# A change to a kernel

A Trainium2 kernel in Tile. Each change is traced through the code before it is run; then its result is given, and at the end why.

## The inputs

From the reference program:

~~~python
D_MODEL = 2048
BATCH = 1
SEQ = 512
DEPTH = 2
N_MIXERS = 2
N_ATTN_LAYERS = (DEPTH + 1) // 2
N_RWKV_LAYERS = DEPTH // 2
N_VRES_LAYERS = max(N_RWKV_LAYERS - 1, 0)
DA_HEAD_DIM = 128
DA_VALUE_DIM = 2 * DA_HEAD_DIM
DA_HEADS = D_MODEL // DA_VALUE_DIM
DA_WIDTH = DA_HEADS * DA_VALUE_DIM
DA_IN_COLS = 4 * DA_WIDTH
ROPE_THETA = 10000.0
Q_BLOCK = 128
RW_HEAD_DIM = 64
RW_HEADS = D_MODEL // RW_HEAD_DIM
RW_WIDTH = RW_HEADS * RW_HEAD_DIM
DECAY_RANK = max(32, int(round(1.8 * D_MODEL ** 0.5 / 32)) * 32)
ICLR_RANK = max(32, int(round(1.8 * D_MODEL ** 0.5 / 32)) * 32)
VRES_RANK = max(32, int(round(1.3 * D_MODEL ** 0.5 / 32)) * 32)
RW_IN_COLS = 4 * RW_WIDTH + DECAY_RANK + ICLR_RANK
RW_SPLITS = [RW_WIDTH, 2 * RW_WIDTH, 3 * RW_WIDTH, 4 * RW_WIDTH, 4 * RW_WIDTH + DECAY_RANK]
GN_EPS = 64e-5
NORM_EPS = 1e-6
kernel_name = "hybrid_diffattn_rwkv7_interleaved"
F32 = jnp.float32
~~~

The reference program's inputs, by name, type and shape:

~~~text
x: float32 [1, 512, 2048]
positions: int32 [1, 512]
norm_w: float32 [2, 2048]
da_w_in: float32 [1, 2048, 8192]
da_q_gain: float32 [1, 128]
da_k_gain: float32 [1, 128]
da_lam_q1: float32 [1, 128]
da_lam_k1: float32 [1, 128]
da_lam_q2: float32 [1, 128]
da_lam_k2: float32 [1, 128]
da_subln_w: float32 [1, 256]
da_w_out: float32 [1, 2048, 2048]
rw_w_in: float32 [1, 2048, 8384]
rw_mu: float32 [1, 8384]
rw_w0: float32 [1, 2048]
rw_decay_up: float32 [1, 96, 2048]
rw_a0: float32 [1, 2048]
rw_iclr_up: float32 [1, 96, 2048]
rw_k_k: float32 [1, 2048]
rw_k_a: float32 [1, 2048]
rw_r_k: float32 [1, 32, 64]
rw_gn_w: float32 [1, 2048]
rw_gn_b: float32 [1, 2048]
rw_w_out: float32 [1, 2048, 2048]
rw_vres_down: float32 [0, 2048, 64]
rw_vres_mu: float32 [0, 64]
rw_v0: float32 [0, 2048]
rw_vres_up: float32 [0, 64, 2048]
~~~

## The kernel

This version passes the check below. Parts that the changes do not touch are left out, as marked.

~~~python
import math
from contextlib import ExitStack
import numpy as np
import concourse.bacc as _bacc
import concourse.bass as bass
import concourse.tile as tile
from concourse import mybir
from concourse._compat import with_exitstack
from concourse.bass_utils import run_bass_kernel_spmd
from concourse.masks import make_identity
F32 = mybir.dt.float32
F32R = mybir.dt.float32r
# ... lines 13 to 19 left out
P = 128
D = 2048
T = 512
KT = D // P
NT = T // P
NH = 8
# ... lines 26 to 45 left out
    y = sh[:].bitcast(F32)
    for i in range(3):
        nc.vector.tensor_mul(t[:], y, y)
        nc.vector.scalar_tensor_tensor(t[:], t[:], -0.5, v, ALU.mult, ALU.mult)
        o = out if i == 2 else y
        nc.vector.scalar_tensor_tensor(o, t[:], 1.5, y, ALU.add, ALU.mult)
def load_w(g, raw, block, k0, ks, queue=None):
    with g.tc.issue_after(g.last) if g.last and not queue else ExitStack():
        ld = (queue or g.nc.sync).dma_start(out=raw[:, ks, :], in_=block[:, k0 + ks.start : k0 + ks.stop, :])
    g.last = ld.ins if g.last and not queue else g.last
    return ld.ins
class Halves:
    def __init__(self, parts, n):
        self.parts, self.n = parts, n
    def __getitem__(self, at):
        return self.parts[at[1] // self.n][at[0], at[1] % self.n, at[2]]
@urgent
def split_w(g, block, kg, cols, k0, raw=None):
    nc = g.nc
    held = raw is not None and block is not None
    if raw is None:
        raw = g.wraw.tile([P, kg, cols], F32, name="wraw", tag="wraw")
        load_w(g, raw, block, k0, slice(0, kg))
    n = kg // 2
    his, los = [], []
    for k in range(0, kg, n):
        hi = g.wh.tile([P, n, cols], F32R, name="wh", tag="wh")
        lo = g.wl.tile([P, n, cols], F32R, name="wl", tag="wl")
        with ExitStack() as after:
            if held and k0 + k < 4:
                for ins in g.made[k0 + k - 1] if k0 + k else [g.made_prm]:
                    after.enter_context(g.tc.issue_after(ins))
            nc.scalar.copy(hi[:], raw[:, k : k + n])
            g.split = nc.vector.tensor_sub(lo[:], raw[:, k : k + n], hi[:].bitcast(F32)).ins
        his.append(hi)
        los.append(lo)
    return Halves(his, n), Halves(los, n)
def mm3(nc, out, aH, aL, bH, bL, start, stop, g=None, skip=False):
    for a, b, s, e in ((aH, bH, start, False), (aH, bL, False, False), (aL, bH, False, stop)):
        m = nc.tensor.matmul(out, a, b, start=s, stop=e, skip_group_check=skip)
        if g:
# ... lines 87 to 94 stand in the diff
            self.wait = next(self.steps, None)
        if g.state and g.later:
            with g.tc.issue_after(g.state.ins):
                g.later.pop(0)()
        g.state = None
        if self.wait is None:
            g.chains.remove(self)
    def finish(self, g):
        while self.wait is not None:
            with g.tc.issue_after(g.m.ins):
                self.step(g)
class Solve:
    def __init__(self, g, steps):
        self.steps = steps
        g.solve = self
        self.step(g)
    def step(self, g, m=None):
        g.at = m
        with g.tc.high_priority(offset=SOLVE):
            self.wait = next(self.steps, None)
        if self.wait is None:
            g.solve = None
    def finish(self, g):
        while self.wait is not None:
# ... lines 119 to 124 stand in the diff
            g.solve.step(g, m)
# ... lines 126 to 132 stand in the diff
    nc = g.nc
    pts = [g.pp.tile([P, 512], F32, name="pp", tag="pp") if t < npp else
           g.ps.tile([P, 512], F32, name="pt", tag="pb", bufs=2) for t in range(NT)]
    KG = 1024 // cols
    m = None
    for k0 in range(0, KT, KG):
        raw, fine = g.first.pop(0) if g.first else (None, False)
        if fine:
            more(1, None)
        wh, wl = split_w(g, block, KG, cols, k0, raw)
        slow = more and late and k0 + KG == KT
        by_k = fine or slow or 0 < k0 < KT - KG
        order = [(k, t) for k in range(KG) for t in range(NT)] if by_k else \
                [(k, t) for t in range(NT) for k in range(KG)]
        for i, (k, t) in enumerate(order):
            if more and (fine and i % 2 == 0 or i in (0, 2, 4)):
                more(1 + i // 2 if fine else k0 + (k + 1 + i % 4 // 2 if slow else KG + i // 2), m)
            kk = k0 + k
            s = slice(t * P, (t + 1) * P)
            m = mm3(nc, pts[t][:, :cols], aH[kk][:, s], aL[kk][:, s], wh[:, k, :], wl[:, k, :],
                    kk == 0, kk == KT - 1, g)
    return pts
def fetch_rows(g, pieces, queue, tag="junk", bufs=2):
    t = g.tmpc.tile([P, P], F32, name="prow", tag=tag, bufs=bufs)
    for r0, n, ap in pieces:
        queue.dma_start(out=t[r0 : r0 + n, :], in_=ap)
    return t
def load_rows(g, pieces, rows, queue=None, t=None, o=None):
    nc = g.nc
    t = t or fetch_rows(g, pieces, queue)
    ps = g.ps.tile([P, 512], F32, name="prp", tag="pa", bufs=2)
    nc.tensor.transpose(ps[:, :rows], t[:rows, :], g.ident[:rows, :rows])
    o = o or g.const.tile([P, rows], F32, name=f"prm{pieces[0][2].tensor.name}")
    g.made_prm = nc.vector.tensor_copy(o[:], ps[:, :rows]).ins
    return o
def rope_tables(g, aps):
    nc = g.nc
    c, tmp = g.lc, g.tmpc
    pos_i = tmp.tile([P, NT], I32, name="pos_i")
    nc.sync.dma_start(out=pos_i[:], in_=aps["positions"].rearrange("o (t p) -> (o p) t", p=P),)
    pos = tmp.tile([P, NT], F32, name="pos")
# ... lines 174 to 180 left out
    MAGIC = 12582912.0
    nc.vector.tensor_scalar(n[:], ang[:], 1.0 / (2 * math.pi), MAGIC, ALU.mult, ALU.add)
    nc.vector.tensor_scalar(n[:], n[:], MAGIC, None, ALU.subtract)
    rest = 2 * math.pi
    for bits in (4, 12, 20, None):
        part = rest if bits is None else math.floor(rest * 2 ** (bits - 2)) / 2 ** (bits - 2)
        rest -= part
        nc.vector.scalar_tensor_tensor(ang[:], n[:], -part, ang[:], ALU.mult, ALU.add)
    nc.vector.tensor_scalar(ang[:], ang[:], math.pi, -math.pi, ALU.min, ALU.max)
    sn = tmp.tile([P, NT, 64], F32, name="sn")
    cs = tmp.tile([P, NT, 64], F32, name="cs")
    nc.scalar.activation(sn[:], ang[:], AF.Sin)
    nc.scalar.activation(cs[:], ang[:], AF.Sin, scale=0.5)
    nc.vector.tensor_mul(cs[:], cs[:], cs[:])
    nc.vector.tensor_scalar(cs[:], cs[:], -2.0, 1.0, ALU.mult, ALU.add)
    g.C = c.tile([P, NT, 2, P], F32, name="ropeC")
    g.S = c.tile([P, NT, 2, P], F32, name="ropeS")
    for i, nm in enumerate(("da_q_gain", "da_k_gain")):
        gn = tmp.tile([P, P], F32, name="gain" + nm)
        nc.sync.dma_start(out=gn[:], in_=aps[nm][0].partition_broadcast(P))
        for t in range(NT):
            nc.vector.tensor_mul(g.C[:, t, i, 0:64], cs[:, t, :], gn[:, 0:64])
            nc.vector.tensor_mul(g.C[:, t, i, 64:128], cs[:, t, :], gn[:, 64:128])
            nc.vector.scalar_tensor_tensor(g.S[:, t, i, 0:64], sn[:, t, :], -1.0, gn[:, 64:128],
                                           ALU.mult, ALU.mult)
            nc.vector.tensor_mul(g.S[:, t, i, 64:128], sn[:, t, :], gn[:, 0:64])
def lambda_full(g, aps):
    nc = g.nc
    e = []
    for i in (1, 2):
        a = g.tmpc.tile([P, P], F32, name=f"lq{i}")
        b = g.tmpc.tile([P, P], F32, name=f"lk{i}")
        nc.sync.dma_start(out=a[:], in_=aps[f"da_lam_q{i}"][0].partition_broadcast(P))
        nc.sync.dma_start(out=b[:], in_=aps[f"da_lam_k{i}"][0].partition_broadcast(P))
        nc.vector.tensor_mul(a[:], a[:], b[:])
        s = g.tmpc.tile([P, 1], F32, name=f"ls{i}")
        nc.vector.reduce_sum(s[:], a[:], AX.X)
        nc.scalar.activation(s[:], s[:], AF.Exp)
        e.append(s)
    g.neglam = g.const.tile([P, 1], F32, name="neglam")
# ... lines 221 to 228 stand in the diff
def rope(g, q, t):
    nc, t1 = g.nc, q.t1s[t]
    t2 = g.work.tile([P, 512], F32, name="t2", tag="p1", bufs=1)
    for c in range(4):
        cs = slice(c * P, (c + 1) * P)
        nc.scalar.activation(t2[:, cs], t1[:, cs], AF.Square, scale=g.rstd0[:, t : t + 1],
                             accum_out=q.ss[:, t, c : c + 1])
    t1v = t1[:].rearrange("p (a b c) -> p a b c", a=2, b=2)
    t2v = t2[:].rearrange("p (a b c) -> p a b c", a=2, b=2)
    def tab(x, lo, hi):
        return x[:, t, :, None, lo:hi].to_broadcast([P, 2, 2, hi - lo])
    nc.vector.tensor_mul(t2v[:, :, :, 0:64], t1v[:, :, :, 64:128], tab(g.S, 0, 64))
    nc.vector.tensor_mul(t2v[:, :, :, 64:128], t1v[:, :, :, 0:64], tab(g.S, 64, 128))
    nc.vector.tensor_mul(t1v, t1v, tab(g.C, 0, P))
    nc.vector.tensor_add(t1[:], t1[:], t2[:])
def norm_qk(g, q):
    nc, ss, rr = g.nc, q.ss, q.rr
    nc.vector.tensor_scalar(ss[:], ss[:], 1.0 / P, EPS, ALU.mult, ALU.add)
    rsqrt(g, rr[:].rearrange("p t c -> p (t c)"), ss[:].rearrange("p t c -> p (t c)"), 4 * NT, "r16")
    nc.vector.tensor_mul(rr[:], rr[:], g.rstd0[:, :, None].to_broadcast([P, NT, 4]))
    nc.vector.tensor_scalar(q.sq[:], rr[:, :, 0:2], P ** -0.5, None, ALU.mult)
    for t in range(NT):
        for c in (2, 3):
            cs = slice(c * P, (c + 1) * P)
            nc.scalar.activation(q.t1s[t][:, cs], q.t1s[t][:, cs], AF.Copy, scale=rr[:, t, c : c + 1])
def head_qk(g, qk):
    q = QK(g)
    for t in range(NT):
        with g.tc.high_priority(offset=AHEAD):
            g.nc.scalar.copy(q.t1s[t][:], qk[t][:])
    for t in range(NT):
        rope(g, q, t)
    norm_qk(g, q)
    return q
def head_qkT(g):
    w = g.work
    return (w.tile([P, 4, T], F32R, name="qkT", tag="qkT", bufs=1),
            w.tile([P, 4, T], F32R, name="qkL", tag="qkL", bufs=1))
def keys(g, q, qkT, gap):
    for t in range(NT):
        turn_qk(g, q.t1s, *qkT, t)
        yield gap
def turn_qk(g, t1s, qkT, qkL, t):
    nc = g.nc
    pt = g.ps.tile([P, 512], F32, name="pt", tag="pb")
    for c in range(4):
        nc.tensor.transpose(pt[:, c * P : (c + 1) * P], t1s[t][:, c * P : (c + 1) * P], g.ident[:])
    ts = slice(t * P, (t + 1) * P)
    pv = pt[:].rearrange("p (c q) -> p c q", c=4)
    nc.scalar.copy(qkT[:, :, ts], pv)
    nc.vector.tensor_sub(qkL[:, :, ts], pv, qkT[:, :, ts].bitcast(F32))
class VG:
    def __init__(self, g):
        self.V = g.work.tile([P, NT, 256], F32R, name="V", tag="V", bufs=1)
        self.VL = g.work.tile([P, NT, 256], F32R, name="VL", tag="VL", bufs=1)
        self.G = g.work.tile([P, NT, 256], F32, name="G", tag="G", bufs=1)
    def convert(self, g, t, vg):
        nc, w, V, VL, G = g.nc, g.work, self.V, self.VL, self.G
# ... lines 287 to 292 left out
def attention(g, h, qkT, qkL, sq, vg, gap, rows=None, yT=None):
    nc, w = g.nc, g.work
    V, VL, G = vg.V, vg.VL, vg.G
    blocks = [Ctx() for _ in range(NT)]
    def scores(t):
# ... lines 298 to 302 left out
        for c in range(2):
            s = g.ps.tile([P, 512], F32, name="sc", tag="pa", bufs=2)
            ts = slice(t * P, (t + 1) * P)
            mm3(nc, s[:, :N], qkT[:, c, ts], qkL[:, c, ts], qkT[:, 2 + c, 0:N], qkL[:, 2 + c, 0:N], True, True)
# ... lines 307 to 321 left out
    def turn(t):
# ... lines 323 to 326 left out
        b.at = w.tile([P, 512], F32R, name="at", tag="at", bufs=1)
        b.al = w.tile([P, 512], F32R, name="al", tag="al", bufs=1)
        nc.scalar.copy(b.at[:, :N], pt[:, :N])
        nc.vector.tensor_sub(b.al[:, :N], pt[:, :N], b.at[:, :N].bitcast(F32))
    def weigh(t):
        b = blocks[t]
        o = g.ps.tile([P, 512], F32, name="o", tag="pc")
        for i in range(t + 1):
            bs = slice(i * P, (i + 1) * P)
            mm3(nc, o[:, :256], b.at[:, bs], b.al[:, bs], V[:, i, :], VL[:, i, :], i == 0, i == t)
# ... lines 337 to 343 left out
    def turn_y(t):
# ... lines 345 to 348 left out
        to = yT[:, :, ts] if yT is not None else w.tile([P, 2, P], F32, name="yT", tag="yT", bufs=1)
        for c in range(2):
            nc.scalar.activation(to[:, c, :], pt[:, c * P : (c + 1) * P], AF.Copy, scale=g.subw[:, c : c + 1])
        if yT is None:
# ... lines 353 to 366 left out
    if yT is not None:
# ... lines 368 to 378 left out
class Feed:
    def __init__(self, g, src, n, home):
        self.g, self.src, self.n, self.home, self.raw, self.rows = g, src, n, home, [], []
        self.load(6)
        self.split(4)
# ... lines 384 to 393 left out
class Tokens:
    def __init__(self, parts):
        self.parts = parts
    def __getitem__(self, at):
        return self.parts[at[1]][at[0], at[2]]
class Rows:
    def __init__(self, pairs, i):
        self.pairs, self.i = pairs, i
    def __getitem__(self, k):
        return self.pairs[k][self.i]
KP = 8
# ... lines 405 to 407 left out
class Seven:
    def __init__(self, g, aps):
        self.g, self.made = g, 0
        self.win = aps["da_w_in"]
        tags = [t for t in LOW for _ in range(LOW[t])]
        n = len(GROUPS)
        self.S = {nm: [g.low.tile([P, 2, 2, 256], F32R, name=nm, tag=t, bufs=LOW[t]) for t in tags[n * i : n * i + n]]
                  for i, nm in enumerate(("S1", "S2", "S4"))}
        self.T = g.work.tile([P, KP, 512], F32, name="T", tag="T", bufs=1)
    def banks(self):
        g = self.g
        self.B, self.A = [[g.pp.tile([P, 512], F32, name="pp", tag="pp") for _ in range(2)] for _ in range(2)]
        self.U, self.W = [[g.const.tile([P, 512], F32, name="u", tag=f"dd{i}{x}") for x in "HL"] for i in range(2)]
    def forms(self, n, _):
# ... lines 422 to 427 left out
        with self.g.tc.high_priority(offset=0):
            self.form_sums(i)
    def form_sums(self, i):
# ... lines 431 to 433 left out
        tops, lows = [g.work.tile([P, 2, 512], F32, name="form", tag=("V", "VL", "G", "qkL")[(2 * i + x) % 3], bufs=1)
                      for x in range(2)]
        for o, kb in ((tops, k0), (lows, KP + k0)):
# ... lines 437 to 459 left out
    @property
    def ahead(self):
        return self.g.tc.high_priority(offset=AHEAD)
    def raw(self, n, k0, half, h):
        with self.ahead:
            raw = self.g.wraw.tile([P, n, 512], F32, name="wraw", tag="wraw")[:]
        self.fetch(raw, k0, half, h)
        return [raw]
    def prime(self, h):
        for k, n in GROUPS:
            self.fetch(self.T[:, k : k + n], KP + k, QH, h)
    def split(self, raws):
        g, out = self.g, []
        with self.ahead:
            for raw in raws:
                for k in range(raw.shape[1]):
                    hi = g.wh.tile([P, 512], F32R, name="wh", tag="wh")
                    lo = g.wl.tile([P, 512], F32R, name="wl", tag="wl")
                    g.nc.scalar.copy(hi[:], raw[:, k])
                    g.nc.vector.tensor_sub(lo[:], raw[:, k], hi[:].bitcast(F32))
                    out.append((hi, lo))
        return out
    def rows(self, k0, half):
        return lambda k, t: [x[k0 + k][:, half * 256 + t * P : half * 256 + t * P + P] for x in (self.g.hH, self.g.hL)]
    def form(self, nm):
        return lambda k, t: [self.S[nm][k // 2][:, k % 2, i, t * P : t * P + P] for i in range(2)]
    def product(self, out, lhs, raw, then=None, first=True, end=True):
        for k, n in GROUPS:
            raws = raw(k, n)
            for i, w in enumerate(self.split(raws)):
                for t in range(2):
                    mm3(self.g.nc, out[t][:], *lhs(k + i, t), w[0][:], w[1][:], first and k + i == 0,
                        end and k + i == KP - 1, self.g, True)
            if then:
                then(k, n, raws)
    def copy(self, out, ps):
        with self.g.tc.high_priority(offset=SCAN):
            for o, x in zip(out, ps):
                self.g.nc.scalar.copy(o[:], x[:])
    def take(self, out, x, y, op=ALU.add):
# ... lines 500 to 517 stand in the diff
            def then(k, n, raws):
                self.fetch(T[:, k : k + n], k0 + k, half, h, True)
            return then
        def renew(k, n, raws):
# ... lines 522 to 530 stand in the diff
            return held[-1]
        def widen(k, n, raws):
            for i, x in enumerate(raws):
                self.fetch(x, k + i, QH, h, True)
        P1 = self.rows(0, 1), tile_of, grow(0, VH)
        P2 = self.rows(0, 0), keep, widen
        P3 = self.rows(KP, 0), lambda k, n: self.raw(n, KP + k, VH, h)
        P4 = self.form("S2"), tile_of, grow(KP, VH)
        P5 = self.rows(KP, 1), tile_of, renew
        P6 = self.form("S1"), lambda k, n: held[k // 2]
        P7 = self.form("S4"), tile_of, grow(0, QH)
        sub = ALU.subtract
# ... lines 543 to 549 stand in the diff
            self.copy(U, B)
            self.product(B, *P7)
# ... lines 552 to 557 stand in the diff
            self.take(W, W, A)
            self.product(A, *P6)
            self.take(q01, q01, B, sub)
            self.take(W, W, B)
            self.product(B, *P5)
            qkT = scores()
            late = (W, B)
# ... lines 565 to 570 stand in the diff
            self.product(A, *P4, first=False)
            self.copy(W, B)
            self.product(B, *P6)
            self.take(q01, q01, A, sub)
            self.take(W, W, A)
            self.product(A, *P5)
            qkT = scores()
# ... lines 578 to 584 stand in the diff
        with g.tc.high_priority(offset=AHEAD if h == NH - 1 else 0):
            for t, x in ((2, W[0]), (3, W[1]), (0, U[0]), (1, U[1])):
                vg.convert(g, t, x)
        self.A, self.B = B, A
        return qkT + (q.sq, vg)
NS = 6
KG = 2
PLACES = {"11": (0, 0), "12": (0, 1), "21": (1, 0), "22": (1, 1)}
def sum_forms(g, src, i, rows, homes):
    nc = g.nc
    for r, k0 in zip(rows, (i * KG, NS + i * KG)):
        nc.gpsimd.dma_start(out=r, in_=src[k0 * P : (k0 + KG) * P, :].rearrange("(k p) t -> p k t", p=P))
    (a, b), (c, d) = [(r[:, :, 0:256], r[:, :, 256:512]) for r in rows]
    out = {}
    for nm, o, x, y, op in (("S1", d, b, d, ALU.subtract), ("S3", b, a, b, ALU.subtract),
                            ("S2", d, d, a, ALU.subtract), ("S4", c, c, d, ALU.add)):
        with g.tc.issue_after(g.rowsplit):
            nc.vector.tensor_tensor(out=o, in0=x, in1=y, op=op)
        tags = homes[i][nm]
        n = KG if len(tags) < 2 * KG else 1
        if len(tags) == 1:
            pool, t, m = tags[0]
            both = pool.tile([P, 2, n, 256], F32R, name="f" + nm, tag=t, bufs=m)
            at = [both[:, 0], both[:, 1]]
        else:
            at = [x[0].tile([P, n, 256], F32R, name="f" + nm, tag=x[1], bufs=x[2])[:] if type(x) is tuple else x
                  for x in tags]
        out[nm] = []
        for x in range(KG // n):
            hi, lo, v = at[2 * x], at[2 * x + 1], o[:, x * n : (x + 1) * n]
            nc.scalar.copy(hi, v)
            nc.vector.tensor_sub(lo, v, hi.bitcast(F32))
            out[nm] += [(hi[:, k], lo[:, k]) for k in range(n)]
    return out
def add_w(g, raw, w, k0, c):
    g.nc.gpsimd.dma_start(out=raw, in_=w[c // 512, :, k0 : k0 + KG, :], accum_op=ALU.add)
def seven(g, w, load, rows, sums, c1, c2, acc, Ts, banks, done, begin=None):
    nc = g.nc
    def products(out, lhs, wt, first, end):
        for k in range(KG):
            for t in range(2):
                aH, aL = lhs(k, t)
                mm3(nc, out[t][:], aH, aL, wt[0][:, k, :], wt[1][:, k, :], first and k == 0, end and k == KG - 1,
# ... lines 628 to 630 left out
    def prod(out, i, form, raw, first=False, end=False):
# ... lines 632 to 637 left out
        products(out, lhs, wt, first, end)
    def plain(i, c, *outs):
        k0 = 2 * NS + i * KG
        wt = split_w(g, None, KG, 512, 0, load(k0, c))
        for out, t0, first, end in outs:
            products(out, block(k0, t0), wt, first, end)
    def take(nm, ps, op=ALU.add):
        with g.tc.high_priority(offset=SCAN):
            for t in range(2):
                nc.vector.tensor_tensor(out=acc[nm][t], in0=acc[nm][t], in1=ps[t][:], op=op)
    N = NS // KG
    last = N - 1
    X, y, z = banks(0), banks(1), banks(2)
    for i in range(N):
        load_w(g, Ts[i], w[c1 // 512], i * KG, slice(0, KG))
        prod(X, i, "11", Ts[i], i == 0, i == last)
# ... lines 654 to 663 left out
    for i in range(N):
        prod(y, i, "S1", Ts[i], i == 0, i == last)
# ... lines 666 to 668 left out
    for i in range(N):
        prod(X, i, "S2", Ts[i], end=i == last)
# ... lines 671 to 682 left out
    for i in range(N):
        prod(X, i, "S3", b22[i], end=i == last)
# ... lines 685 to 687 left out
    for i in range(N):
        if i == last and begin:
            begin(g.m)
        prod(z, i, "22", Ts[i], i == 0, i == last)
    take("21", z)
    done("21")
def loader(g, w, homes):
    homes = list(homes)
    def load(k0, c):
        homes.append(homes.pop(0))
        pool, tag, bufs = homes[-1]
        raw = pool.tile([P, KG, 512], F32, name="wraw", tag=tag, bufs=bufs)
# ... lines 700 to 706 left out
def layer0(g, aps):
# ... lines 708 to 710 left out
    with ExitStack() as cx:
# ... lines 712 to 716 left out
        def load_x(xt, cs, at):
            with tc.issue_after(g.last) if g.last else ExitStack():
                g.last = nc.sync.dma_start(
                    out=xt[:, :, at], in_=aps["x"][0, :, cs].rearrange("(t p) c -> p t c", p=P)).ins
        def load_first(k0, ks, queue=None):
            return load_w(g, g.first[k0 // 2][0], aps["da_w_in"][0, 0], k0, ks, queue)
        warm = g.ps.tile([P, 512], F32, name="warm", tag="pa", bufs=2)
        def warm_up(n, m=None):
            for _ in range(n):
# ... lines 726 to 728 left out
        with tc.high_priority(offset=AHEAD):
            xs += [xp.tile([P, NT, 512], F32, name=f"x{cb}") for cb in range(4)]
            g.first += [(g.wraw.tile([P, 2, 512], F32, name="wraw", tag="wraw"), i == 0) for i in range(3)]
            at = lambda k, n: (xs[k // 4], slice(k * P, (k + n) * P), slice(k % 4 * P, (k % 4 + n) * P))
            load_x(*at(0, 1))
            warmed = warm_up(5)
            g.prm_a = load_rows(g, [(0, 32, aps["norm_w"].rearrange("l (k p) -> (l k) p", p=P))], 32, nc.scalar)
            first = load_first(0, slice(0, 1), nc.scalar)
            on = g.const.tile([P, 1], F32, name="on")
            nc.vector.memset(on[:], 0.0)
            g.on = on
            with tc.issue_after(first):
                nc.scalar.copy(on[:], on[:])
            load_x(*at(1, 1))
            load_first(0, slice(1, 2))
            load_x(*at(2, 1))
            load_first(2, slice(0, 2))
            load_x(*at(3, 1))
            load_x(*at(4, 2))
            load_first(4, slice(0, 2))
            for k in range(6, KT, 2):
                load_x(*at(k, 2))
        g.last = None
        g.hH, g.hL, g.made = [], [], []
        def more(n, m):
            for k in range(len(g.hH), min(n, KT)):
                ps = g.ps.tile([P, 512], F32, name="xT", tag="pa", bufs=2)
                cb, c0 = k // 4, k % 4 * P
                for t in range(NT):
                    with tc.issue_after(m.ins if m else warmed):
                        last = nc.tensor.transpose(ps[:, t * P : (t + 1) * P], xs[cb][:, t, c0 : c0 + P], g.ident[:])
                if k == 0:
                    warm_up(7, last.ins)
                with tc.high_priority(offset=AHEAD):
                    g.made.append(make_h(g, ps, k))
        qk0 = unit_tok(g, g.hH, g.hL, aps["da_w_in"][0, 0], 512, more=more)
        sc = g.tmpc.tile([P, NT, 4], F32, name="ssc")
        for cb in range(4):
            for t in range(NT):
                junk = xp.tile([P, 512], F32, name="junkx", tag="junkx")
                with tc.issue_after(g.made[min(4 * cb + 4 + t, KT - 1)][0]):
                    nc.scalar.activation(junk[:], xs[cb][:, t, :], AF.Square, accum_out=sc[:, t, cb : cb + 1])
        nc.vector.reduce_sum(ss[:], sc[:], AX.X)
        nc.vector.tensor_scalar(ss[:], ss[:], 1.0 / D, EPS, ALU.mult, ALU.add)
        g.rstd0 = g.const.tile([P, NT], F32, name="rstd0")
        g.hrstd0 = g.const.tile([P, NT], F32, name="hrstd0")
        rsqrt(g, g.rstd0[:], ss[:], NT, "r4")
        nc.vector.tensor_scalar(g.hrstd0[:], g.rstd0[:], 0.5, None, ALU.mult)
        with tc.issue_after(g.made[9][0]), tc.issue_after(g.made[9][1]):
            rope_tables(g, aps)
            lambda_full(g, aps)
        g.subw = g.lc.tile([P, 2], F32, name="subw")
        nc.sync.dma_start(out=g.subw[:], in_=aps["da_subln_w"][0].rearrange("(c p) -> p c", p=P))
        with tc.issue_after(g.made[9][1]):
            nc.vector.tensor_scalar(g.subw[:], g.subw[:], 1.0 - LAMBDA_INIT, None, ALU.mult)
        g.mask = g.lc.tile([P, T], BF16, name="mask")
        nc.gpsimd.memset(g.mask[:], 0.0)
        nc.gpsimd.affine_select(out=g.mask[:], in_=g.mask[:], compare_op=ALU.is_ge, fill=NEG,
                                base=(NT - 1) * P, pattern=[[-1, T]], channel_multiplier=1)
    with ExitStack() as cx:
        g.work = cx.enter_context(tc.tile_pool(name="work", bufs=2))
        u = Seven(g, aps)
        q, qkT = head_qk(g, qk0), head_qkT(g)
        Chain(g, keys(g, q, qkT, 20), 112)
        vg = unit_tok(g, g.hH, g.hL, aps["da_w_in"][0, 1], 512, more=u.forms, late=False)
        for c in list(g.chains):
            c.finish(g)
        out = VG(g)
        for t in range(NT):
            out.convert(g, t, vg[t])
        before = qkT + (q.sq, out)
        g.tmpc = g.work
        Chain(g, rwkv_consts(g, aps))
# ... lines 802 to 808 stand in the diff
                    Tt[:, k % 4])
        rows = feed.rows
        ch = Chain(g, attention(g, NH - 1, *before, 22, rows, Tt[:, 4:6]), 12)
        def all_rows(n, m):
            feed(n, m)
            if n >= KT - 1:
                ch.finish(g)
        yH, yL = Rows(rows, 0), Rows(rows, 1)
        g.ssx = g.const.tile([P, NT, 4], F32, name="ssx")
        g.hH, g.hL, xs = [], [], []
        def new_x(cb):
            w = g.work
            if cb < 2:
                xq = w.tile([P, NT, 512], F32, name="xq", tag=("qkT", "qkL")[cb], bufs=1)
            elif cb == 2:
                xq = Tokens([w.tile([P, 512], F32, name="xq", tag="t1", bufs=4) for _ in range(NT)])
            else:
                both = [w.tile([P, 2, 512], F32, name="xq", tag=t, bufs=1) for t in ("VL", "V")]
                xq = Tokens([x[:, i] for x in both for i in range(2)])
            for t in range(NT):
                nc.sync.dma_start(out=xq[:, t, :], in_=aps["x"][0, t * P : (t + 1) * P, cb * 512 : cb * 512 + 512])
            xs.append(xq)
            return xq
        def store_x(cb, t):
            xr = xs[cb][:, t, :]
            junk = g.ps.tile([P, 512], F32, name="junkx", tag="pb")
            with tc.high_priority(offset=SCAN if cb > 1 else 0):
                nc.scalar.activation(junk[:], xr, AF.Square, accum_out=g.ssx[:, t, cb : cb + 1])
            nc.scalar.dma_start(out=g.xd[t * P : (t + 1) * P, cb * 512 : cb * 512 + 512], in_=xr)
        sums = []
        one = lambda *tags: [(g.const if t[:2] == "dd" else g.low if t in LOW else g.work, t, LOW.get(t, 1))
                             for t in tags]
        homes = ({"S1": one("dd0H", "dd0L"), "S2": one("BKT"), "S4": one("BKT"), "S3": one("VS")},
                 {"S1": one("VS"), "S2": one("AR"), "S4": one("AR"), "S3": one("AR")},
                 {"S1": one("BK"), "S2": one("LT"), "S4": one("dd1H", "dd1L"), "S3": one("p0", "p1")})
        def all_sums(n, _):
            if n >= 4 * len(sums) + 2 and len(sums) < NS // KG:
                sums.append(sum_forms(g, g.yd, len(sums), [Tt[:, 2 * i : 2 * i + 2] for i in range(2)], homes))
        for cb in range(2):
            pts = unit_tok(g, yH, yL, aps["da_w_out"][cb], 512, more=(all_rows, all_sums)[cb],
                           late=cb == 0)
# ... lines 850 to 859 left out
        def banks(i):
            if i < 2:
                return [g.pp.tile([P, 512], F32, name="pp", tag="pp") for _ in range(2)]
            return [g.ps.tile([P, 512], F32, name="z", tag="pa", bufs=2) for _ in range(2)]
        load = loader(g, aps["da_w_out"], ((g.wraw, "wraw", 3), (g.work, "G", 1), (g.wraw, "wraw", 3),
                                              (g.wraw, "wraw", 3)))
        rs = g.work.tile([P, NT], F32, name="rs1", tag="al", bufs=1)
        ss = g.work.tile([P, NT], F32, name="ss1", tag="yT", bufs=1)
# ... lines 868 to 888 left out
        def half_h(k, half, m, bank=(g.ps, "pa", 2)):
            ps = bank[0].tile([P, 512], F32, name="xT", tag=bank[1], bufs=bank[2])
            for i in range(2):
                xq, c0 = xs[(k + i) // 4], (k + i) % 4 * P
                for t in range(2):
                    tt, at = 2 * half + t, (2 * i + t) * P
                    if c0 == 0 and half:
                        scale((k + i) // 4, tt)
                    with tc.issue_after(m.ins) if m else ExitStack():
                        nc.tensor.transpose(ps[:, at : at + P], xq[:, tt, c0 : c0 + P], g.ident[:])
# ... lines 899 to 920 left out
        for i, (k, half) in enumerate(turns):
# ... lines 922 to 935 left out
        for i in range(2):
            m = shift_mix(g, pts[i], RK, g.mut[:, i : i + 1], g.omut[:, i : i + 1], "t1", 4)
# ... lines 938 to 941 left out
def make_h(g, ps, col, k=None, half=None):
# ... lines 943 to 946 left out
    s = slice(0, T) if half is None else slice(256 * half, 256 * half + 256)
    hh, hl = [x[-1 if k is None else k][:, s] for x in (g.hH, g.hL)]
# ... lines 949 to 952 left out
def split_act(g, src, pool, tag):
    nc = g.nc
    hh = pool.tile(list(src.shape), F32R, name="sH" + tag, tag=tag + "H", bufs=1)
    hl = pool.tile(list(src.shape), F32R, name="sL" + tag, tag=tag + "L", bufs=1)
# ... lines 957 to 959 left out
def unit_chan(g, block, cols, step=P, more=None, behind=(), pts=None):
    nc = g.nc
    n = cols // step
    pts = pts or [g.pp.tile([P, 512], F32, name="pp", tag="pp") for _ in range(n)]
    KG = 8 if cols == P else 4
    m = None
    for k0 in range(0, KT, KG):
        wh, wl = split_w(g, block, KG, cols, k0)
        for k, c in [(k, c) for k in range(KG) for c in range(n)]:
            s = slice(c * step, (c + 1) * step)
            kk = k0 + k
            if more and c == 0:
                more(kk + 2, m)
            m = mm3(nc, pts[c][:step, :], wh[:, k, s], wl[:, k, s], g.hH[kk][:], g.hL[kk][:],
                    kk == 0, kk == KT - 1, g)
            for at, follow in behind:
                if 3 * kk + 3 == at:
# ... lines 977 to 979 left out
def shift_mix(g, ps, rows, mu, omu, tag, bufs=2):
    nc, w = g.nc, g.work
# ... lines 982 to 992 left out
def rwkv_consts(g, aps):
# ... lines 994 to 997 left out
    pbs = [(16 * i, 16, r16(r)) for i, r in enumerate(rows)]
# ... lines 999 to 1022 left out
    for nm, first, second in (("bk_s0", "hkk", "hka"), ("bk_b0", "hkk", "omka"),
                              ("bk_s1", "hka", "hkk"), ("bk_b1", "omka", "hkk")):
        o = c.tile([P, 16], F32, name="prm_" + nm)
        nc.vector.tensor_copy(o[:C], g.prm[first][:C])
# ... lines 1027 to 1029 left out
def rwkv_masks(g):
# ... lines 1031 to 1047 left out
    bones = g.work.tile([P, P], F32, name="bones", tag="X", bufs=1)
# ... lines 1049 to 1063 left out
def soon(g, pieces=None):
    pieces = g.soon if pieces is None else pieces
    while pieces:
        pieces.pop(0)()
def stage1(g, j, k, up):
    nc, w = g.nc, g.work
# ... lines 1070 to 1073 left out
    for i, nm in enumerate(("hw0", "ha0")):
# ... lines 1075 to 1100 left out
    def queries():
        soon(g)
        nc.vector.tensor_mul(p.f[:], p.f[:], k[:])
        nc.vector.scalar_tensor_tensor(p.AR[:, :, 0, :], ch(k[:]), col("nkk"), p.E[:, :, 0:C], ALU.mult, ALU.mult)
        nc.vector.tensor_mul(l[:], ch(k[:]), l[:])
        g.soon.append(scales)
# ... lines 1107 to 1110 left out
    def keys():
        soon(g)
        nc.vector.tensor_mul(p.BK[:], p.BK[:], l[:, :, None, :].to_broadcast([P, NC_, 2, C]))
        k2 = w.tile([P, T], F32, name="k2", tag="thg", bufs=1)
        nc.scalar.activation(k2[:], k[:], AF.Square, scale=col("kk"))
        p.k2 = split_act(g, k2[:], w, "x")
        nc.vector.tensor_add(p.gam[:, 0 : NC_ - 1], m[:, 0 : NC_ - 1], m[:, 1:NC_])
        nc.scalar.activation(p.gam[:, 0 : NC_ - 1], p.gam[:, 0 : NC_ - 1], AF.Exp)
    g.later += [decays, queries, keys]
# ... lines 1120 to 1129 left out
def gram(g, j, p):
    nc, w, BK = g.nc, g.work, p.BK
    p.G = w.tile([P, NC_, 2, 2, C], F32, name="G1", tag="G1", bufs=2)
    halves = []
    for c0, tag in ((0, "pb"), (4, "pc")):
        gp = [g.ps.tile([P, 512], F32, name="gp", tag=tag, bufs=2) for _ in range(2)]
# ... lines 1136 to 1141 left out
    with g.tc.high_priority(offset=AHEAD):
# ... lines 1143 to 1156 left out
def norms(g, j, p, m):
    nc, w = g.nc, g.work
# ... lines 1159 to 1189 left out
def behind(g, ins, m=None):
    m = m or g.at
# ... lines 1192 to 1194 left out
def t_solve(g, j, p):
    nc, w = g.nc, g.work
# ... lines 1197 to 1234 left out
def t_first(g, j, p):
    nc, w = g.nc, g.work
# ... lines 1237 to 1239 left out
    N = NC_ * HALF
# ... lines 1241 to 1244 left out
    for _, _, _, hi in BLOCKS:
        nc.scalar.copy(p.X[hi], px[hi, :N].rearrange("p (c s) -> p c s", c=NC_))
    for h, b0, _, _ in BLOCKS:
        r_ = slice(b0, b0 + C)
        nc.scalar.copy(p.G[r_, :, 0, h, :], p.AR[r_, :, 0, :])
def t_second(g, j, p):
    nc, TT, px = g.nc, g.TT[j % 2], p.px
    N = NC_ * HALF
# ... lines 1253 to 1256 left out
    for h, b0, lo, _ in BLOCKS:
        nc.scalar.copy(TT[lo, :, h, HALF:C], px[lo, N:].rearrange("p (c s) -> p c s", c=NC_))
GAP_X, GAP_T = 19, 8
def stage_v(g, j, p, vps):
    nc, w = g.nc, g.work
# ... lines 1262 to 1269 left out
def turn_values(g, p):
    nc, w, v = g.nc, g.work, p.v
# ... lines 1272 to 1279 left out
def gate(g, j, gps, tag="v"):
    nc, w = g.nc, g.work
# ... lines 1282 to 1286 left out
def gated(g, j, p, gt, last=False):
    assert p.done
    g.nc.vector.tensor_mul(gt[:], gt[:], p.y[:])
    if last:
# ... lines 1291 to 1293 left out
def chain(g, j, p, delay, gap, gap_s, others=(), whole=False):
    def steps():
# ... lines 1296 to 1301 left out
    p.chain = Chain(g, steps(), delay)
    return p.chain
def scan_pair(g, j, p, gap, gap_s, others):
    nc, w, VS = g.nc, g.work, p.VS
# ... lines 1306 to 1346 left out
    with g.tc.high_priority(offset=AHEAD):
        normal(g, p)
def outputs(g, j, p):
    nc = g.nc
    p.Y = [g.ps.tile([P, 512], F32, name="Y", tag="pc", bufs=2) for _ in range(2)]
    place = lambda h, c: p.Y[h][c % 2 * C : c % 2 * C + C, c // 2 * C : c // 2 * C + C]
    for c in range(NC_):
        for h, _ in HEADS:
# ... lines 1355 to 1360 left out
def centre(g, p):
    nc, w, Y = g.nc, g.work, p.Y
# ... lines 1363 to 1369 left out
def normal(g, p):
    nc, w, yc = g.nc, g.work, p.yc
# ... lines 1372 to 1392 left out
def layer1(g, aps):
    nc, tc = g.nc, g.tc
    with ExitStack() as cx:
        g.lc = cx.enter_context(tc.tile_pool(name="lc1", bufs=1))
        g.work = cx.enter_context(tc.tile_pool(name="work1", bufs=2))
        rwkv_masks(g)
        w = g.work
        g.ys = [w.tile([P, T], F32, name="y", tag="y", bufs=4) for _ in range(4)]
# ... lines 1401 to 1425 left out
        for j in range(D // P):
# ... lines 1427 to 1457 left out
            def finished(m, i=j - LAG):
                with tc.issue_after(m.ins):
                    gated(g, i, pairs[i], held)
                g.ys.extend((held, pairs[i].y))
            if j:
                gps = proj(3, j - 1, behind=[(36, finished)] if j >= LAG else ())
                held = gate(g, j - 1, gps, None)
# ... lines 1465 to 1467 left out
        gts = [held, gate(g, j, proj(3, j), "E")]
# ... lines 1469 to 1491 left out
        def all_sums(n, _):
            if n >= 4 * len(sums) + 2 and len(sums) < NS // KG:
                if sums:
                    both = w.tile([P, 2, KG, 512], F32, name="frow", tag="G1", bufs=2)
                    frow = [both[:, i] for i in range(2)]
                else:
                    frow = [g.low.tile([P, KG, 512], F32, name="frow", tag=t, bufs=1)[:] for t in ("LT", "BK")]
                sums.append(sum_forms(g, g.yd2, len(sums), frow, homes))
        yH, yL = Rows(rows, 0), Rows(rows, 1)
        for cb in range(2):
            cs = slice(cb * 512, (cb + 1) * 512)
            pts = unit_tok(g, yH, yL, aps["rw_w_out"][cb], 512, 2, more=(all_rows, all_sums)[cb],
                           late=cb == 0)
            for t in range(NT):
                if not cb:
                    xr = w.tile([P, 512], F32, name="xr1", tag=("r", "k", "th0", "th1")[t], bufs=1)
                elif t % 2 == 0:
                    xr = wide = g.low.tile([P, 2, 512], F32, name="xr1", tag="AR", bufs=3)
                xr = wide[:, t % 2, :] if cb else xr
                nc.sync.dma_start(out=xr[:], in_=g.xd[t * P : (t + 1) * P, cs])
                nc.vector.tensor_add(xr[:], xr[:], pts[t][:])
                nc.scalar.dma_start(out=aps["out"][t * P : (t + 1) * P, cs], in_=xr[:])
        acc = {}
        for nm in ("11", "21", "22", "12"):
            t, c = PLACES[nm]
            a = g.low.tile([P, 2, 512], F32, name="acc", tag="AR", bufs=3)
            nc.sync.dma_start(out=a[:], in_=g.xd[t * 256 : t * 256 + 256, 1024 + c * 512 : 1536 + c * 512].rearrange(
                "(t p) c -> p t c", p=P))
            acc[nm] = [a[:, i, :] for i in range(2)]
        def done(nm):
            t, c = PLACES[nm]
            for i, a in enumerate(acc[nm]):
                r0 = (2 * t + i) * P
                nc.scalar.dma_start(out=aps["out"][r0 : r0 + P, 1024 + c * 512 : 1536 + c * 512], in_=a)
        def banks(i):
            if i == 0:
                return [g.pp.tile([P, 512], F32, name="pp", tag="pp") for _ in range(2)]
            return [g.ps.tile([P, 512], F32, name="pt", tag=("pb", "pc")[i - 1], bufs=2) for _ in range(2)]
        Ts = [flat(x) for x in g.TT] + [g.low.tile([P, KG, 512], F32, name="T2", tag="BK", bufs=1)]
        load = loader(g, aps["rw_w_out"], ((g.wraw, "wraw", 3), (w, "G1", 2), (g.wraw, "wraw", 3), (g.low, "LT", 1),
                                              (g.wraw, "wraw", 3), (w, "G1", 2)))
        seven(g, aps["rw_w_out"], load, rows, sums, 1024, 1536, acc, Ts, banks, done)
@with_exitstack
# ... lines 1535 to 1541 stand in the diff
    g.wl = ctx.enter_context(tc.tile_pool(name="wlp", bufs=4))
    g.low = ctx.enter_context(tc.tile_pool(name="low", bufs=1))
    g.const = ctx.enter_context(tc.tile_pool(name="const", bufs=1))
    g.wraw = ctx.enter_context(tc.tile_pool(name="wrawp", bufs=3))
    g.small = ctx.enter_context(tc.tile_pool(name="small", bufs=3))
    dr = ctx.enter_context(tc.tile_pool(name="dr", bufs=1, space=DRAM))
    g.yd = dr.tile([D, T], F32, name="yd")
    g.yd2 = dr.tile([D, T], F32, name="yd2")
    g.xd = aps["x1"] if "x1" in aps else dr.tile([T, D], F32, name="xd")
    g.nd = dr.tile([2, 2, 2, NG, NC_, HALF], F32, name="nd")
    g.ident = g.const.tile([P, P], F32, name="ident")
    make_identity(nc, g.ident)
    for n, layer in ((4, layer0), (2, layer1)):
        with tc.tile_pool(name="pp", bufs=n, space=PSUM) as g.pp, \
                tc.tile_pool(name="ps", bufs=1, space=PSUM) as g.ps:
            layer(g, aps)
_INS = ["x", "positions", "norm_w", "da_w_in", "da_q_gain", "da_k_gain", "da_lam_q1", "da_lam_k1", "da_lam_q2",
        "da_lam_k2", "da_subln_w", "da_w_out", "rw_w_in", "rw_mu", "rw_w0", "rw_decay_up", "rw_a0", "rw_iclr_up",
        "rw_k_k", "rw_k_a", "rw_r_k", "rw_gn_w", "rw_gn_b", "rw_w_out"]
ORDERS = {1: (1, 0, 2), 2: (2, 1, 0, 3), 3: (2, 3, 1, 0, 4), 4: (4, 2, 1, 0, 3, 5)}
def kernel(**inputs):
    nc = _bacc.Bacc("TRN2", target_bir_lowering=False, num_devices=1, dynamic_dma_scratch_size=1024)
    arrays, aps = {}, {}
    given = {n: np.ascontiguousarray(inputs[n]) for n in _INS}
    blocks = lambda a, *n: np.ascontiguousarray(a.reshape(KT, P, *n).transpose(*ORDERS[len(n)]))
    win, given["rw_lora"] = np.split(given["rw_w_in"][0], [4 * D], axis=1)
    given["da_w_in"] = blocks(given["da_w_in"][0], 2, 2, NH, 256).reshape(NH, 2, P, KT, 512)
    given["rw_w_in"] = blocks(win, 4, D // P, P)
    given["rw_lora"] = blocks(given["rw_lora"], 2 * RK)
    for n in ("da_w_out", "rw_w_out"):
        given[n] = blocks(given[n][0], 4, 512)
    given["inv_freq"] = (np.float32(10000.0) ** (-np.arange(0, P, 2, dtype=np.float32) / np.float32(P))).astype(
        np.float32)
    for n, a in given.items():
        arrays[f"in_{n}_dram"] = a
        aps[n] = nc.dram_tensor(f"in_{n}_dram", a.shape, mybir.dt.from_np(a.dtype), kind="ExternalInput").ap()
    aps["out"] = nc.dram_tensor("out_0_dram", (T, D), F32, kind="ExternalOutput").ap()
    with tile.TileContext(nc) as tc:
        body(tc, nc, aps)
    r = run_bass_kernel_spmd(nc, [arrays], core_ids=[0])
    return r.results[0]["out_0_dram"].reshape(1, T, D)
~~~

## The check

Each version is built for the chip and then run in the instruction-level simulator with its race detector on. The run must end, and the outputs must be finite and agree with the reference within bounds. A version can fail by a data race, a semaphore race, a deadlock, NaN or inf, wrong values, a read of memory that it has not written, or a refusal by the build. The simulator fills memory that was never written with NaN and refuses most reads of bytes that still belong to an earlier tile. Tile gives a tile its slot at its first write; tiles of one tag take their slots in the order in which the code first writes them, while other ready work may be reordered; a deadlock over slots is found when the kernel is built.

## Change 1, to the kernel above

~~~diff
--- before.py
+++ after.py
@@ -87,8 +87,8 @@
             tick(g, m)
     return m
 class Chain:
-    def __init__(self, g, steps, delay=0):
-        self.steps, self.wait = steps, delay
+    def __init__(self, g, steps, delay=0, at=0):
+        self.steps, self.wait, self.at = steps, delay, at
         g.chains.append(self)
     def step(self, g):
         with g.tc.high_priority(offset=SCAN):
@@ -119,6 +119,7 @@
             self.step(g)
 def tick(g, m):
     g.m = m
+    g.ticks += 1
     if g.solve:
         g.solve.wait -= 1
         if g.solve.wait <= 0:
@@ -126,7 +127,7 @@
     if g.chains:
         c = g.chains[0]
         c.wait -= 1
-        if c.wait <= 0:
+        if c.wait <= 0 and g.ticks >= c.at:
             with g.tc.issue_after(m.ins):
                 c.step(g)
 def unit_tok(g, aH, aL, block, cols, npp=NT, more=None, late=True):
@@ -221,8 +222,9 @@
     nc.vector.tensor_sub(g.neglam[:], e[1][:], e[0][:])
     nc.vector.tensor_scalar(g.neglam[:], g.neglam[:], LAMBDA_INIT, None, ALU.subtract)
 class QK:
-    def __init__(self, g):
-        self.t1s = [g.work.tile([P, 512], F32, name="t1", tag="t1", bufs=4) for _ in range(NT)]
+    def __init__(self, g, n=NT):
+        self.more = lambda n: [g.work.tile([P, 512], F32, name="t1", tag="t1", bufs=4) for _ in range(n)]
+        self.t1s = self.more(n)
         self.sq = g.small.tile([P, NT, 2], F32, name="sq", tag="sq")
         self.ss = g.small.tile([P, NT, 4], F32, name="ss", tag="ss", bufs=2)
         self.rr = g.small.tile([P, NT, 4], F32, name="rr", tag="rr", bufs=2)
@@ -500,18 +502,17 @@
         with self.g.tc.high_priority(offset=SCAN):
             for o, a, b in zip(out, x, y):
                 self.g.nc.vector.tensor_tensor(out=o[:], in0=a[:], in1=b[:], op=op)
-    def queries(self, q):
+    def queries(self, q, last):
         for t in range(NT):
             rope(self.g, q, t)
         norm_qk(self.g, q)
         qkT = head_qkT(self.g)
-        Chain(self.g, keys(self.g, q, qkT, 9), 56)
+        turning = Chain(self.g, keys(self.g, q, qkT, 4 if last else 9), 1, self.g.ticks + 80)
+        self.turning = None if last else turning
         return qkT
     def head(self, h):
         g, A, B, U, W, T = self.g, self.A, self.B, self.U, self.W, self.T
-        q = QK(g)
-        q01, q23 = q.t1s[:2], q.t1s[2:]
-        held = []
+        q, q01, q23, held = QK(g, 0), [], [], []
         def tile_of(k, n):
             return [T[:, k : k + n]]
         def grow(k0, half):
@@ -522,9 +523,10 @@
             if h + 1 < NH:
                 self.fetch(T[:, k : k + n], KP + k, QH, h + 1)
         def keep(k, n):
-            if k:
+            if k + n < KP:
                 held.append(self.raw(n, k, VH, h))
             else:
+                q23.extend(q.more(2))
                 held.append([x[:, None, :] for x in q23])
                 for i, x in enumerate(held[0]):
                     self.fetch(x, k + i, VH, h)
@@ -543,7 +545,8 @@
         def scores():
             self.take(q01, q01, A if h == 1 else B)
             self.take(q23, A if h == 1 else B, W, sub)
-            return self.queries(q)
+            q.t1s = q01 + q23
+            return self.queries(q, h == NH - 1)
         if h == 1:
             self.product(B, *P3)
             self.product(A, *P2)
@@ -552,6 +555,7 @@
             self.copy(W, A)
             self.take(U, U, A)
             self.product(A, *P1)
+            q01.extend(q.more(2))
             self.copy(q01, B)
             self.take(q01, q01, W, sub)
             self.product(B, *P4)
@@ -565,6 +569,7 @@
         else:
             self.product(B, *P7)
             self.product(A, *P2, end=False)
+            q01.extend(q.more(2))
             self.copy(q01, B)
             self.product(B, *P1)
             self.copy(U, A)
@@ -578,7 +583,7 @@
             self.product(B, *P3)
             self.take(W, W, A)
             late = (U, B)
-        for c in list(g.chains):
+        for c in [c for c in g.chains if c is not self.turning]:
             c.finish(g)
         vg = VG(g)
         self.take(late[0], *late)
@@ -802,7 +807,7 @@
         g.chains[0].step(g)
         u.banks()
         for h in range(1, NH):
-            Chain(g, attention(g, h - 1, *before, 37), 28 if h > 1 else 1)
+            Chain(g, attention(g, h - 1, *before, 36), 14 if h > 1 else 1)
             before = u.head(h)
         Tt = g.work.tile([P, KP, 512], F32, name="Tt", tag="T", bufs=1)
         feed = Feed(g, g.yd, KT - 2, lambda k: g.work.tile([P, T], F32, name="yr", tag="t1", bufs=4)[:] if k & 4 else
@@ -1535,7 +1540,7 @@
 def body(ctx, tc, nc, aps):
     g = Ctx()
     g.nc, g.tc = nc, tc
-    g.last, g.first = None, []
+    g.last, g.first, g.ticks = None, [], 0
     g.chains, g.later, g.soon, g.late, g.state, g.solve = [], [], [], [], None, None
     g.hp = ctx.enter_context(tc.tile_pool(name="hp", bufs=16))
     g.wh = ctx.enter_context(tc.tile_pool(name="whp", bufs=4))
~~~

### Trace

1. The hunks, in the diff's order.
   - `Chain` gains `at`, a floor on a global tick count.
   - `tick` increments `g.ticks` and steps `g.chains[0]` only when `c.wait <= 0 and g.ticks >= c.at`.
   - `QK` takes `n` and a maker `more`. Tag `t1` keeps `bufs=4`, each slot a [128, 512] F32 tile.
   - `queries` starts the key-turning chain with delay 1 and floor `g.ticks + 80`, gap 9 (4 for the last head). It is kept in `self.turning`.
   - `head` starts with empty `q01` and `q23`.
   - `keep` puts its last group, not its first, in `q23`.
   - `q.t1s = q01 + q23` is set in `scores`, and `q01.extend` comes just before `copy(q01, B)`.
   - The finishing loop at the end of a head skips `self.turning`.
   - The attention chain gets gap 36 and delay 14.
   - `body` sets `g.ticks` to 0.

2. New names first. `g.ticks` is set in `body` before any matmul, and `Chain.at` defaults to 0. `self.turning` is first read after `scores()` in the same head, so it has been written. `q.t1s` is empty until `scores` sets it, and its readers, `rope` and `keys` among them, run afterwards. In `more`, the lambda's own `n` shadows the outer one; `q.more(2)` gives two tiles. These names are sound.

3. Does `keep` still match its consumer? `P6` uses `held[k // 2]`, and `S[nm][k // 2]` has `len(GROUPS)` entries. Pairs at k = 0, 2, 4, 6 fit both indices. Trips 0, 2 and 4 append a wraw tile [P, 2, 512], which fills the three wraw buffers. Trip 6 has `k + n == KP`, makes two t1 tiles and fetches rows 6 and 7 into them. `widen` adds to row `k + i` of each, and `split` walks `raw.shape[1]` = 1 for each view. The index agrees, so the values of this reordering hold.

4. How many ticks does a product give? The printed kernel has `tick(g, m)` indented under `if g:` inside the loop of `mm3`, so there is one per matmul, three per `mm3`. `product` passes `self.g`, giving 8 rows x 2 halves x 3 = 48 ticks. The attention's printed `mm3` calls pass no `g` and do not tick.

5. A middle head, h = 2 feeding h = 3. `scores()` runs at tick T, then `self.product(B, *P3)` adds 48 in the same head. The chain steps at T+80, 89, 98 and 107, which are ticks 32, 41, 50 and 59 of the next head. Those are its P7 and the first P2 group. The new `q23` is first written before P2's last group, at that head's tick 84. All four old t1 tiles have been turned by then, so slots are free without any matmul waiting. This case closes.

6. The first head, h = 1. There `self.product(B, *P5)`, `qkT = scores()` and `late = (W, B)` end the branch; no product follows `scores()`. The finishing loop now leaves the turning chain out, so head 2 starts with the chain untouched and exactly at tick T. It is at the front of `g.chains`, since the attention chain of head 0 has been finished and the next one is appended behind it.

7. Head 2 by hand. P7 covers T+1 to T+48. P2 covers T+49 to T+96, its last group being T+85 to T+96. P1 covers T+97 onwards. Turning steps land on T+80 (tile 0), T+89 (tile 1), T+98 (tile 2) and T+107 (tile 3). Each is traced under `with g.tc.issue_after(m.ins)`, so its PE transposes must come after that matmul on the PE queue. The Trainium skill's TensorE page has matmuls starting and completing in program order, and a transpose is a matmul too.

8. Does the new `q23` block at once? Its two fetches stand in code after T+84. Tile 0's slot is released after the transposes at T+80, so `q23[0]` can land. Matmuls T+85 to T+90 need row 6 only. Tile 1's transposes follow T+89, then `q23[1]` gets that slot, and T+91 onwards can run. With slots taken from whatever is free, this squeezes through with no cycle.

9. Then `q01.extend(q.more(2))`, `self.copy(q01, B)` and `self.product(B, *P1)`. The four t1 slots hold the new `q23[0]` and `q23[1]` (read until P6) and the old tiles 2 and 3. The first write of `q01[0]` therefore needs old tile 2 or old tile 3 released. Tile 2's last reader is the group of transposes traced at T+98, tile 3's the one at T+107.

10. Can those transposes run before the copy? The T+98 transposes must follow matmul T+98. That is the second matmul of P1's row 0, half 0, with output `out[0]` = `B[0]`; T+97 is the first, with `start` true. Both overwrite the bank that `copy(q01, B)` reads into `q01[0]`, and the copy precedes them in the code. They must wait for that read.

11. So the copy to `q01[0]` waits for a t1 slot, the slot waits for the tile 2 transposes, those wait behind matmul T+98, and T+98 waits for the copy. Tile 3's transposes sit later still, at T+107. Could priority break this? `high_priority` only changes the choice among ready work, and every edge here is a data, slot or issue-order edge. Could `q23` free a slot? It is read in P6 and rewritten in `scores`, both after P1. The ring stays closed.

12. Does a hidden line alter the count? A tick once per `mm3` instead would push the steps further past P1, with the same ring. `GROUPS` changes only the grouping, since 8 rows per product are fixed by `KP`. Before the change, `c.finish(g)` turned all four tiles at the end of head 1, ahead of any head 2 product, so this ring did not exist.

13. The rest, briefly. For the last head, `self.turning` is None, every chain is finished and the gap 4 is harmless. The attention reading `qkT` stands behind the turning chain in `g.chains`, so it cannot overtake it. Slot memory does not grow.

14. Forecast: values and ordering elsewhere look sound, but the handover from head 1 to head 2 is a certain cycle over the t1 slots, on every schedule. It should be met when the scheduler cannot place `q01[0]`, as a deadlock at the build.

Verdict before the run: it deadlocks (chance of passing: 5 in 100).

### Result

The version deadlocked.

~~~text
DeadlockException: Deadlock detected!
Tile wraw_3074 (needed by I-3075, InstDMACopy from kernel.py::461) is waiting for a slot of tag 'wraw' (without tag= or offset=, a tile's tag is its name) of pool 'wrawp' (bufs=3); all of that tag's slots are held by wraw_2324, wraw_2347, wraw_2370.
Tile Tt_8225 (needed by I-8226, InstDMACopy from kernel.py::389) is waiting for a slot of tag 'T' of pool 'work' (bufs=1); all of that tag's slots are held by T_718.
Tile t1_2432 (needed by I-2434, InstTensorCopy from kernel.py::500) is waiting for a slot of tag 't1' (without tag= or offset=, a tile's tag is its name) of pool 'work' (bufs=4); all of that tag's slots are held by t1_1481, t1_1482, t1_2400, t1_2401.
Tile wh_2492 (needed by I-2494, InstTensorCopy from kernel.py::480) is waiting for a slot of tag 'wh' (without tag= or offset=, a tile's tag is its name) of pool 'whp' (bufs=4); all of that tag's slots are held by wh_2436, wh_2440, wh_2471, wh_2475.
If the tiles on a line above must be live at the same time, raise bufs= for their tag or give some of them another tag.
  line 1584, in kernel: with tile.TileContext(nc) as tc:
~~~

## Trying a fix

Steps 9 to 11 found this ring. `t1_2432` is likely head 2's `q01[0]`; `t1_1481`, `t1_1482` are old tiles 2 and 3, `t1_2400`, `t1_2401` the new `q23`. Head 1 lacks the 48 ticks of a closing `P3`, so its floor must be 80 - 48 = 32.

~~~diff
--- before.py
+++ after.py
@@ -503,10 +503,10 @@
             for o, a, b in zip(out, x, y):
                 self.g.nc.vector.tensor_tensor(out=o[:], in0=a[:], in1=b[:], op=op)
-    def queries(self, q, last):
+    def queries(self, q, last, floor):
         for t in range(NT):
             rope(self.g, q, t)
         norm_qk(self.g, q)
         qkT = head_qkT(self.g)
-        turning = Chain(self.g, keys(self.g, q, qkT, 4 if last else 9), 1, self.g.ticks + 80)
+        turning = Chain(self.g, keys(self.g, q, qkT, 4 if last else 9), 1, self.g.ticks + floor)
         self.turning = None if last else turning
         return qkT
@@ -547,5 +547,5 @@
             self.take(q23, A if h == 1 else B, W, sub)
             q.t1s = q01 + q23
-            return self.queries(q, h == NH - 1)
+            return self.queries(q, h == NH - 1, 32 if h == 1 else 80)
         if h == 1:
             self.product(B, *P3)
~~~

Head 1's keys now turn at ticks 32, 41, 50 and 59 of head 2, as for every middle head. All four old `t1` tiles are released before `q23` is taken at tick 84 and `q01` before `P1`. The earlier transposes need only work that stands before them in the code. The risk left is a second slot fault in left-out lines of the attention or `fetch`, which this deadlock would have hidden. Chance of passing: 86 in 100.

The patched version read memory that it had not written, or went out of bounds.

~~~text
RuntimeError: Attempt to read data for sbuf tensor t1_1481 (id: 287) accessed memory that's potentially conflicting with
  - t1_719 (line 226, id: 141)
~~~

### A second try, on top of the first

The first try cured the slot ring: the build now ends, and a fault that the deadlock hid shows. The run reads `t1_1481`, likely head 1's `q23[0]`, in a slot where only the earlier tile `t1_719` left bytes. In `keep`, the trip at k = 6 appends the `q23` views, which become `held[3]`, but its loop still runs over `held[0]`. That is now the wraw tile of trip 0, so row 6 is fetched over that tile, row 7 is fetched nowhere, and `split` reads `q23` unwritten. Step 3 is wrong in saying that rows 6 and 7 go into the t1 tiles. The changed test `if k + n < KP:` set this off, since `held[0]` fitted only the old first group. The repair must fetch into the group just appended, which is `held[-1]`.

~~~diff
--- before.py
+++ after.py
@@ -529,5 +529,5 @@
                 q23.extend(q.more(2))
                 held.append([x[:, None, :] for x in q23])
-                for i, x in enumerate(held[0]):
+                for i, x in enumerate(held[-1]):
                     self.fetch(x, k + i, VH, h)
             return held[-1]
~~~

Each one-row `q23` view receives its own row, 6 or 7, before `split` reads it and `widen` adds to it, and trip 0's wraw tile keeps its rows for `P6`. The fetch now makes the first write of `q23`, at tick 84, after the last turn at tick 59, so no slot ring returns. What remains is a value or order fault in the left-out part of `fetch`, which seems unlikely. Chance of passing: 88 in 100.

The patched version passed the check.

The run confirms both edits together; the patched version was not run on a chip. They cure both faults, and the handover after head 1 gives up 48 of its 80 ticks of delay. The first try's "must be" is too strong: 32 copies the timing of the middle heads, while for the slots it is enough that the fourth turn, floor plus 27, come no later than tick 96, before the copy. The second cause's "row 7 is fetched nowhere" is false: `widen` still fetches row 7 of `QH`, and trip 0's tile is two rows wide, so the misplaced fetch likely took rows 6 and 7. The second fault lay in printed `keep`, not in left-out lines.

## Why change 1 failed

A tile waits for a slot of its tag, as the message says, and a step issued after a matmul cannot free one for work that this matmul waits on. Before the change, `c.finish(g)` ran the `keys` chain to its end inside head 1, so no later product stood between a turn and its slot.

The second fault has another rule: a new tile must be written before it is read, because its slot may still hold an earlier tile's bytes, and the simulator refuses most such reads, this one included. Before the change, `q23` was both the first entry of `held` and the target of the loop over `held[0]`, so the fixed index was right.

On a chip. The build stops while the instructions are being ordered, so no program exists and nothing reaches a chip.

The trace in hindsight. The forecast of a deadlock was right; steps 9 to 11 decided it.

Step 3 is false in "fetches rows 6 and 7 into them": the loop ran over `held[0]`, trip 0's wraw view, a one-element list. So "the values of this reordering hold" fails too, and so does step 14's "values and ordering elsewhere look sound". Step 8's "Its two fetches" is one, into that wraw tile, so its "`q23[0]` can land" fails as well. Step 5's "first written before P2's last group" is false for the same reason: `split` read `q23` with nothing written to it. The run after the first try stopped on such a read, and the patched version, with `held[-1]`, passed.

Step 10's "Both overwrite the bank" is false for T+98, which has start False and adds; the wait for the copy stands. Groups of two in step 3 lean on the unprinted `GROUPS`.

To carry over. When a chain that frees slots is carried past a head's end, compare the tick of each step that frees a slot, floor plus gaps, with the tick at which the next head needs that slot: here the floor T+80 is before the copy at T+96, but the third and fourth turns are after it. When a list's special entry moves from first to last, recheck every fixed index such as `held[0]`.
